# A change to a kernel

A Trainium2 kernel in Tile for eight cores. Each change is traced through the code before it is run; then its result is given, and at the end why.

## The inputs

From the reference program:

~~~python
D_MODEL = 1024
BATCH = 1
SEQ = 256
DEPTH = 2
M_HEADS = 4
M_HEAD_DIM = 128
M_WIDTH = M_HEADS * M_HEAD_DIM
M_CHUNK = 128
CONV_WIDTH = 4
A_HEADS = 8
A_HEAD_DIM = 64
A_WIDTH = A_HEADS * A_HEAD_DIM
MOBA_BLOCK = 256
MOBA_TOPK = 3
Q_CHUNK = 16
REL_BUCKETS = 32
REL_MAX_DIST = 1024
D_FF_DENSE = 2816
N_EXPERTS = 8
TOP_K = 2
D_FF_EXPERT = 3584
N_DENSE = (DEPTH + 1) // 2
N_MOE = DEPTH // 2
EPS = 1e-6
IN_SIZES = (M_WIDTH, M_WIDTH, M_WIDTH, M_WIDTH, M_HEADS, M_HEADS, A_WIDTH, A_WIDTH, A_WIDTH, D_MODEL, D_MODEL)
IN_WIDTH = sum(IN_SIZES)
kernel_name = 'hybrid_mlstm_moba_moe_block'
_drawn_inputs = setup_float32
def setup_float32(seed: int = 0) -> dict:
    key = jax.random.key(0)
    ks = jax.random.split(key, 24)
    f32 = jnp.float32
    def w(k, shape, fan_in):
        return jax.random.normal(k, shape, f32) * (fan_in ** -0.5)
    def gain(k, shape):
        return 1.0 + 0.05 * jax.random.normal(k, shape, f32)
    return {
        'x': jax.random.normal(ks[0], (BATCH, SEQ, D_MODEL), f32),
        'rel_bias': 0.1 * jax.random.normal(ks[1], (REL_BUCKETS, A_HEADS), f32),
        'mix_norm_g': gain(ks[2], (DEPTH, D_MODEL)),
        'w_in': w(ks[3], (DEPTH, D_MODEL, IN_WIDTH), D_MODEL),
        'conv_w': w(ks[4], (DEPTH, CONV_WIDTH, 2 * M_WIDTH), CONV_WIDTH),
        'conv_b': 0.02 * jax.random.normal(ks[5], (DEPTH, 2 * M_WIDTH), f32),
        'igate_b': 0.1 * jax.random.normal(ks[6], (DEPTH, M_HEADS), f32),
        'fgate_b': 3.0 + 3.0 * jax.random.uniform(ks[7], (DEPTH, M_HEADS), f32),
        'mlstm_norm_g': gain(ks[8], (DEPTH, M_WIDTH)),
        'q_norm_g': gain(ks[9], (DEPTH, A_HEAD_DIM)),
        'k_norm_g': gain(ks[10], (DEPTH, A_HEAD_DIM)),
        'w_branch_a': w(ks[11], (DEPTH, M_WIDTH, D_MODEL), M_WIDTH),
        'w_branch_b': w(ks[12], (DEPTH, A_WIDTH, D_MODEL), A_WIDTH),
        'w_out': w(ks[13], (DEPTH, D_MODEL, D_MODEL), D_MODEL),
        'ffn_norm_g': gain(ks[14], (DEPTH, D_MODEL)),
        'dense_w_gate': w(ks[15], (N_DENSE, D_MODEL, D_FF_DENSE), D_MODEL),
        'dense_w_up': w(ks[16], (N_DENSE, D_MODEL, D_FF_DENSE), D_MODEL),
        'dense_w_down': w(ks[17], (N_DENSE, D_FF_DENSE, D_MODEL), D_FF_DENSE),
        'router_w': w(ks[18], (N_MOE, D_MODEL, N_EXPERTS), D_MODEL),
        'expert_w_gate': w(ks[19], (N_MOE, N_EXPERTS, D_MODEL, D_FF_EXPERT), D_MODEL),
        'expert_w_up': w(ks[20], (N_MOE, N_EXPERTS, D_MODEL, D_FF_EXPERT), D_MODEL),
        'expert_w_down': w(ks[21], (N_MOE, N_EXPERTS, D_FF_EXPERT, D_MODEL), D_FF_EXPERT),
    }
def setup_float32(seed=0):
    import zlib
    import numpy as np
    out = dict(_drawn_inputs(seed))
    spreads = {}
    factors = {'igate_b': 64.0, 'q_norm_g': 4.535, 'k_norm_g': 3.655}
    for name, (base, spread) in spreads.items():
        noise = np.random.default_rng([zlib.crc32(name.encode()), seed]).standard_normal(out[name].shape)
        drawn = base * np.exp(spread * noise) if base else spread * noise
        out[name] = jnp.asarray(drawn.astype(out[name].dtype))
    for name, factor in factors.items():
        out[name] = (out[name] * factor).astype(out[name].dtype)
    return out
def setup_inputs():
    return {k: jnp.asarray(v).astype(jnp.bfloat16) for k, v in setup_float32(0).items()}
~~~

## The kernel

This version passes the check below. Parts that the changes do not touch are left out, as marked.

~~~python
import math
import ml_dtypes
import numpy as np
import concourse.bass as bass
from concourse import mybir
BF = mybir.dt.bfloat16
F32 = mybir.dt.float32
I32 = mybir.dt.int32
U16 = mybir.dt.uint16
ALU = mybir.AluOpType
AF = mybir.ActivationFunctionType
AX = mybir.AxisListType
GROUPS = [list(range(8))]
EPS = 1e-6
CAP = 128
FE = 1792
DBG = None
def input_shard_spec():
    c8 = ("core_a", "core_b", "hbm")
    return {
        "rel_bias": (None, c8),
        "w_branch_a": (None, None, c8),
# ... lines 23 to 45 left out
def kernel(tc, ins, outs):
# ... lines 47 to 49 left out
    SYNC = mybir.DependencyInfo(mybir.DependencyClass.Sync, mybir.DependencyReason.DATA)
# ... lines 51 to 53 left out
    NSYNC = mybir.DependencyInfo(mybir.DependencyClass.NoSync, mybir.DependencyReason.DATA)
    gate = [None]
    def wload(dst, src):
        i = nc.sync.dma_start(out=dst, in_=src)
        if gate[0] is not None:
            tc.add_manual_dep(i.ins, gate[0].ins.name, SYNC, reason="load window")
            gate[0] = None
        return i
# ... lines 62 to 64 left out
    EN = mybir.EngineType
    order = tc.manual_schedule(engines={EN.PE, EN.Activation, EN.DVE, EN.SP})
    with wp_cm as wp, ap_cm as ap, pp_cm as pp, order:
        def at(name, shape, dt=F32, tag=None, bufs=1):
            return ap.tile(shape, dt, name=name, tag=tag or name, bufs=bufs)
        def ps(name, shape, dt=F32, tag="m", bufs=4):
            return pp.tile(shape, dt, name=name, tag=tag, bufs=bufs)
        win_a, win_b, win_st, wab, wout = [], [], [], [], []
        for l, (o1, o2) in enumerate(((0, 16384), (37888, 54272))):
            win_a.append(wp.tile([128, 8, 194], BF, name=f"wina{l}", offset=o1))
            win_b.append(wp.tile([128, 8, 256], BF, name=f"winb{l}", offset=o1 + 3104))
            win_st.append(wp.tile([128, 4, 8, 128], BF, name=f"wst{l}", offset=o1 + 7200))
            wab.append(wp.tile([128, 8, 128], BF, name=f"wab{l}", offset=o2))
            wout.append(wp.tile([128, 8, 128], BF, name=f"wout{l}", offset=o2 + 2048))
        wfg = wp.tile([128, 8, 352], BF, name="wfg", offset=20480)
        wfu = wp.tile([128, 8, 352], BF, name="wfu", offset=20480 + 5632)
        wfd = wp.tile([128, 3, 1024], BF, name="wfd", offset=20480 + 11264)
        xt = wp.tile([128, 2, 1024], BF, name="xt", offset=58368 + 4 * 16384)
        hb = wp.tile([128, 2, 1024], BF, name="hb", offset=58368 + 4 * 16384 + 4096)
        hT = wp.tile([128, 8, 256], BF, name="hT", offset=58368 + 4 * 16384 + 8192)
# ... lines 85 to 89 left out
        def load_a(l, part):
            wi = ins["w_in"][l].rearrange("(c p) f -> p c f", p=128)
            t = win_a[l]
            if part == 0:
                wload(t[:, :, 2:66], wi[:, :, bass.ds(2056 + pid * 64, 64)])
                wload(t[:, :, 66:130], wi[:, :, bass.ds(2568 + pid * 64, 64)])
            else:
                for g, base in ((0, 2048), (1, 2052)):
                    wload(t[:, :, g:1 + g], wi[:, :, bass.ds(base + pid // 2, 1)])
                wload(t[:, :, 130:194], wi[:, :, bass.ds(3080 + pid * 64, 64)])
        def load_st(l, t):
            wi = ins["w_in"][l].rearrange("(c p) f -> p c f", p=128)
            wload(win_st[l][:, t], wi[:, :, bass.ds((hd, hd + 512, 3592 + pid * 128, 4616 + pid * 128)[t], 128)])
        def load_b(l):
            wi = ins["w_in"][l].rearrange("(c p) f -> p c f", p=128)
            for i, c0 in enumerate((1024 + pid * 64, 1024 + oth, 1536 + pid * 64, 1536 + oth)):
                wload(win_b[l][:, :, i * 64:(i + 1) * 64], wi[:, :, bass.ds(c0, 64)])
        def load_branch(l):
            wload(wab[l][0:64], ins["w_branch_a"][l].rearrange("(r p) f -> p r f", p=64))
            wload(wab[l][64:128], ins["w_branch_b"][l].rearrange("(r p) f -> p r f", p=64))
            wload(wout[l][:], ins["w_out"][l].rearrange("(r p) f -> p r f", p=128))
# ... lines 111 to 124 left out
        def preload(func):
            nc.scalar.activation(out=junk[:], in_=onesf[:, 0:1], func=func)
# ... lines 127 to 129 left out
        U = at("U", [128, 128])
        nc.gpsimd.affine_select(out=U[:], in_=onesf[:], pattern=[[1, 128]], compare_op=ALU.is_ge, fill=0.0, base=0, channel_multiplier=-1)
        ident = at("ident", [128, 128], BF)
# ... lines 133 to 135 left out
        dgc = at("dgc", [128, 2, 2, 5, 128], BF)
# ... lines 137 to 162 left out
        def rsqrt_pow(o, i, n):
            nc.gpsimd.tensor_tensor(out=o, in0=i, in1=mhalf[:, 0:n], op=ALU.pow)
        def exchange(dst, src, pattern, kind):
            with tc.collective(replica_groups=GROUPS, shared_outs=[dst], sems=1) as cc:
                (recv,) = cc.sems
                inc = cc.remote_dma_broadcast_einops(dst, src, remote_sem=recv, **{kind: pattern})
                cc.wait_inc(recv, inc, acquire=[dst])
        def allgather(name, src, F, dt=BF):
            dst = at(name, [128, 8, F], dt, tag="ex", bufs=2)
            exchange(dst[:], src, "R p f -> S p R f", "repeat")
            return dst
# ... lines 174 to 177 left out
        hlo = wp.tile([128, 8, 256], BF, name="hlo", offset=58368 + 5 * 16384)
        ss0 = at("ss0", [128, 2])
        nc.scalar.activation(out=hb[:, 0, :], in_=xt[:, 0, :], func=AF.Square, accum_out=ss0[:, 0:1])
        def warm(n, w=None):
            if w is None:
                w = ps("warm", [128, 512])[:]
            for _ in range(n):
                nc.tensor.matmul(w, lhsT=ident[:], rhs=zer[:].to_broadcast([128, 512]), start=True, stop=True)
# ... lines 186 to 189 left out
        scr = nc.dram_tensor("bias_scr", [128 * 384], BF, kind="Internal")
# ... lines 191 to 233 left out
        def conv_diags(l, part=None):
            for t in range(2):
                for w in range(5):
                    j = 4 + 8 * t + 4 * l + w if w < 4 else 2 * t + l
                    if part is not None and part != (5 * t + w < 4):
                        continue
                    if part == 0:
                        nc.scalar.activation(out=dgc[:, l, t, w, :], in_=ident[:], func=AF.Copy, scale=cc_[:, j:j + 1])
                        continue
                    nc.vector.tensor_scalar(out=dgc[:, l, t, w, :], in0=ident[:], scalar1=cc_[:, j:j + 1], scalar2=None, op0=ALU.mult)
# ... lines 244 to 247 left out
        cf = at("cf", [128, 25])
        gqf = at("gqf", [64, 2])
        def params():
            rp = ps("rp", [128, 25], BF)
            nc.tensor.transpose(rp[:], Rr[:], ident[0:25, 0:25])
            nc.vector.tensor_copy(cf[:], rp[:])
            nc.vector.tensor_scalar(out=gqf[:], in0=cf[0:64, 21:23], scalar1=0.125, scalar2=None, op0=ALU.mult)
        maskp = at("maskp", [128, 128])
        nc.gpsimd.tensor_scalar(out=maskp[:], in0=U[:], scalar1=-1e30, scalar2=1e30, op0=ALU.mult, op1=ALU.add)
        iota1 = at("iota1", [128, 128], BF)
        nc.gpsimd.iota(iota1[:], pattern=[[1, 128]], base=1, channel_multiplier=0, allow_small_or_imprecise_dtypes=True)
        def bcast_cols(name, cols):
            dg = at(name + "d", [128, 2, 128], F32, tag="Mm")
            for h in range(2):
                nc.vector.tensor_scalar(out=dg[:, h, :], in0=identf[:], scalar1=cols[:, h:h + 1], scalar2=None, op0=ALU.mult)
            p = ps(name + "p", [128, 256])
            for h in range(2):
                nc.tensor.matmul(p[:, h * 128:(h + 1) * 128], lhsT=onesf[:], rhs=dg[:, h, :], start=True, stop=True)
            return p
        def row_scales(mst):
            rc = at("rc", [128, 2], F32, bufs=2)
            rsqrt_pow(rc[:], mst[:], 2)
            return rc
        def row_bcast(rc):
            p = bcast_cols("rb", rc)
            rbc = at("rbc", [128, 256], F32, bufs=1)
            nc.scalar.copy(rbc[:], p[:])
            return rbc
# ... lines 276 to 295 left out
        def mixer(l, hsrc, mst, rc, xT, lo=None, after_e1=None, after_e2=None, after_a=None):
# ... lines 297 to 340 left out
                zp = ps(f"zp{t}", [128, 256], tag="big", bufs=2)
# ... lines 342 to 360 left out
                cp = ps(f"cp{t}", [128, 256], tag="big", bufs=2)
# ... lines 362 to 371 left out
            M = at("M", [128, 256], F32, tag="t256b")
# ... lines 373 to 384 left out
            nc.vector.tensor_tensor(out=Mm[:], in0=M[:].rearrange("p (h t) -> p h t", h=2), in1=maskp[:].unsqueeze(1).to_broadcast([128, 2, 128]), op=ALU.add)
            nc.vector.scalar_tensor_tensor(out=qk2[:, 1, :], in0=th[1][:], scalar=1.0, in1=cps_[1][:], op0=ALU.add, op1=ALU.mult)
            wT = at("wTt", [128, 384], F32, tag="wT")
            nc.scalar.activation(out=wT[:, 128:256], in_=M[:, 128:256], func=AF.Exp, scale=-1.0, bias=uc[:, 0:1])
            nc.scalar.activation(out=qkT[:, 0, :], in_=qkp[:, 0, :], func=AF.Copy, scale=gqf[:, l:l + 1])
            nc.vector.tensor_scalar(out=qkT[:, 1, :], in0=qkp[:, 1, :], scalar1=cf[0:64, 23 + l:24 + l], scalar2=None, op0=ALU.mult)
            nc.scalar.activation(out=wT[:, 0:128], in_=Mm[:, 0, :], func=AF.Exp, scale=-1.0, bias=uc[:, 0:1])
            nc.scalar.activation(out=wT[:, 256:384], in_=Mm[:, 1, :], func=AF.Exp, scale=-1.0, bias=uc[:, 1:2])
            pb = ps("pb", [128, 2, 512], tag="tg", bufs=1)
            for k in range(4):
                nc.tensor.matmul(pb[:, 0, 0:256], lhsT=hsrc(k)[:, 0:128], rhs=wb[:, k, :], start=(k == 0), stop=False)
# ... lines 396 to 404 left out
            nc.tensor.matmul(lp[:, 0:128], lhsT=qkT[:, 0, 0:128], rhs=qkT[:, 1, 0:128], start=True, stop=False)
            nc.tensor.matmul(lp[:, 0:128], lhsT=ident[:], rhs=Bm[:, 128:256], start=False, stop=True)
            nc.tensor.matmul(lp[:, 128:384], lhsT=qkT[:, 0, 128:256], rhs=qkT[:, 1, :], start=True, stop=False)
            nc.tensor.matmul(lp[:, 128:384], lhsT=ident[:], rhs=Bm[:], start=False, stop=True)
            vaug = at("vaug", [128, 2, 129], BF)
            so = at("so", [128, 2, 128], F32)
            nc.vector.memset(vaug[:, :, 128:129], 1.0)
            rch = at("rch", [128, 2])
            nc.vector.tensor_scalar(out=rch[:], in0=rc[:], scalar1=0.5, scalar2=None, op0=ALU.mult)
            nc.scalar.activation(out=vaug[:, 0, 0:128], in_=pb[:, 0, 0:128], func=AF.Copy, scale=rc[:, 0:1])
            for k in range(8):
                nc.tensor.matmul(pb[:, 1, 0:256], lhsT=hsrc(k)[:, 128:256], rhs=wb[:, k, :], start=(k == 0), stop=(k == 7))
# ... lines 417 to 421 left out
            P = at("P", [128, 384], BF)
            sm = at("sm", [128, 2])
            nc.scalar.activation(out=P[:, 0:128], in_=lp[:, 0:128], func=AF.Exp, bias=nmax[:, 0:1], accum_out=sm[:, 0:1])
            nc.scalar.activation(out=P[:, 128:384], in_=lp[:, 128:384], func=AF.Exp, bias=nmax[:, 1:2], accum_out=sm[:, 1:2])
            nc.scalar.activation(out=vaug[:, 1, 0:128], in_=pb[:, 1, 0:128], func=AF.Copy, scale=rc[:, 1:2])
            rsm = at("rsm", [128, 2])
            nc.vector.reciprocal(rsm[:], sm[:])
            nc.vector.tensor_scalar(out=P[:, 0:128], in0=P[:, 0:128], scalar1=rsm[:, 0:1], scalar2=None, op0=ALU.mult)
            nc.vector.tensor_scalar(out=P[:, 128:384], in0=P[:, 128:384], scalar1=rsm[:, 1:2], scalar2=None, op0=ALU.mult)
            for h in range(2):
                nc.scalar.activation(out=so[:, h, :], in_=pb[:, h, 128:256], func=AF.Tanh, scale=rch[:, h:h + 1])
            npn = ps("npn", [128, 2, 129])
            nc.tensor.matmul(npn[:, 0, :], lhsT=pT[:, 0:128], rhs=vaug[:, 0, :], start=True, stop=True)
# ... lines 435 to 437 left out
            for b in range(3):
                nc.tensor.transpose(ptp[:, b * 128:(b + 1) * 128], P[:, b * 128:(b + 1) * 128], ident[:])
            gp = [ps(f"gp{t}", [128, 256], tag="big", bufs=2) for t in range(2)]
            def gmm(t, ks):
                for k in ks:
                    nc.tensor.matmul(gp[t][:], lhsT=st[:, 2 + t, k, :], rhs=hsrc(k), start=(k == 0), stop=(k == 7))
            gmm(0, range(3))
            warm(1)
            mt = at("mt", [128, 2])
            nc.vector.tensor_add(mt[:], Fc[:], mp[:])
            emt = at("emt", [128, 2])
            nc.scalar.activation(out=emt[:], in_=mt[:], func=AF.Exp, scale=-1.0)
            w2 = at("w2", [128, 2, 128], F32, tag="t256a")
            nc.vector.scalar_tensor_tensor(out=w2[:], in0=so[:], scalar=1.0, in1=npn[:, :, 0:128], op0=ALU.add, op1=ALU.mult)
            ssh = at("ssh", [128, 2])
            hsq = at("hsq", [128, 2, 128], F32, tag="t256b")
            nc.scalar.activation(out=hsq[:, 0, :], in_=w2[:, 0, :], func=AF.Square, accum_out=ssh[:, 0:1])
            nc.vector.scalar_tensor_tensor(out=hsq[:, 1, :], in0=w2[:, 1, :], scalar=1.0, in1=w2[:, 1, :], op0=ALU.mult, op1=ALU.mult, accum_out=ssh[:, 1:2])
            PT = at("PT", [128, 384], BF)
# ... lines 457 to 461 left out
            gmm(0, range(3, 8))
            warm(2)
            den = at("den", [128, 2])
            nc.vector.tensor_tensor(out=den[:], in0=npn[:, :, 128], in1=emt[:], op=ALU.max)
            nc.vector.scalar_tensor_tensor(out=den[:], in0=npn[:, :, 128], scalar=-1.0, in1=den[:], op0=ALU.mult, op1=ALU.max)
            nc.vector.scalar_tensor_tensor(out=den[:], in0=den[:], scalar=4.0 * EPS, in1=den[:], op0=ALU.mult, op1=ALU.mult)
            msh = at("msh", [128, 2])
            nc.vector.scalar_tensor_tensor(out=msh[:], in0=ssh[:], scalar=1.0 / 128, in1=den[:], op0=ALU.mult, op1=ALU.add)
            rsh = at("rsh", [128, 2])
            rsqrt_pow(rsh[:], msh[:], 2)
            nc.scalar.copy(mine[64:128, :], op[64:128, :])
            ha = at("ha", [128, 2, 64], F32)
            for h in range(2):
                nc.vector.tensor_scalar(out=ha[:, h, :], in0=w2[:, h, 0:64], scalar1=rsh[:, h:h + 1], scalar2=None, op0=ALU.mult)
            htp = ps("htp", [64, 256])
            for h in range(2):
                nc.tensor.transpose(htp[:, h * 128:(h + 1) * 128], ha[:, h, :], identf[:])
            gate[0] = nc.vector.tensor_scalar(out=mine[0:64, :], in0=htp[:], scalar1=cf[0:64, 19 + l:20 + l], scalar2=None, op0=ALU.mult)
            dbg(f"mine{l}", mine[:])
            ev = allgather("ev1", mine[:], 256)
            sg = at("sg", [128, 2, 256], F32)
            for t in range(2):
                if t:
                    gmm(1, range(8))
                nc.vector.tensor_tensor(out=sg[:, t, :], in0=gp[t][:], in1=rbc[:], op=ALU.mult)
                nc.scalar.activation(out=sg[:, t, :], in_=sg[:, t, :], func=AF.Tanh, scale=0.5)
                nc.gpsimd.tensor_scalar(out=sg[:, t, :], in0=sg[:, t, :], scalar1=0.5, scalar2=0.5, op0=ALU.mult, op1=ALU.add)
            if after_e1:
                after_e1()
            warm(4)
            yab = ps("yab", [128, 2, 512], tag="tg", bufs=1)
            ya, yb = yab[:, 0, 0:256], yab[:, 1, 0:256]
            for r in range(8):
# ... lines 495 to 503 left out
            ev = allgather("ev2", ym[:], 256)
            warm(8)
            if after_e2:
                after_e2()
# ... lines 508 to 512 left out
            dbg(f"xmix{l}", xn[:])
            return xn
        def reduce_parts(recv, tag="m"):
            p = ps("rsum", [128, 256])
            for r in range(8):
                nc.tensor.matmul(p[:], lhsT=ident[:], rhs=recv[:, r, :], start=(r == 0), stop=(r == 7))
            return p
        xT = at("xT", [128, 256], F32, bufs=2)
        gu_off = [58368 + 16384 * g for g in range(5)] + [0, 16384]
        dn_off = [37888, 46080, 140288, 148480, 58368, 66560, 74752]
        def plain(dst, src):
            nc.sync.dma_start(out=dst, in_=src)
        def gu_half(t, g, q, ld):
            for s, nm in enumerate(("expert_w_gate", "expert_w_up")):
                c0 = 0
                while c0 < 512:
                    e, col = divmod(g * 512 + c0, FE)
                    n = min(512 - c0, FE - col)
                    ld(t[:, s, 4 * q:4 * q + 4, c0:c0 + n], ins[nm][0, e].rearrange("(c p) f -> p c f", p=128)[:, 4 * q:4 * q + 4, col:col + n])
                    c0 += n
        def load_gu(g, ld=None):
            t = wp.tile([128, 2, 8, 512], BF, name=f"gu{g}", offset=gu_off[g])
            for q in range(2):
                gu_half(t, g, q, ld or wload)
            return t
        def load_dn(g, ld=None):
            ld = ld or wload
            t = wp.tile([128, 4, 1024], BF, name=f"dn{g}", offset=dn_off[g])
            for q in range(2):
                e, r0 = divmod(g * 512 + q * 256, FE)
                ld(t[:, 2 * q:2 * q + 2, :], ins["expert_w_down"][0, e][r0:r0 + 256, :].rearrange("(c p) f -> p c f", p=128))
            return t
        gu_t, d_t = [], []
        halves = {}
        def half_gu(g, q):
            if q == 0:
                halves[g] = wp.tile([128, 2, 8, 512], BF, name=f"gu{g}", offset=gu_off[g])
            gu_half(halves[g], g, q, wload)
            if q:
                gu_t.append(halves[g])
        half_gu(0, 0)
        def own_x():
            xtp = ps("xtp", [128, 256], BF)
            for h in range(2):
                nc.tensor.transpose(xtp[:, h * 128:(h + 1) * 128], xs[:, h, :], ident[:])
            nc.vector.tensor_copy(xT[:], xtp[:])
        def w1():
            own_x()
            half_gu(0, 1)
        rw = at("rw", [128, 8])
        def w2():
            half_gu(1, 0)
            conv_diags(1)
            nc.vector.tensor_copy(rw[:], rwb[:])
        def w3():
            load_a(1, 0)
            load_a(1, 1)
            load_st(1, 0)
            load_st(1, 1)
            load_b(1)
            load_st(1, 2)
            load_st(1, 3)
# ... lines 575 to 577 left out
        def ffn_mm(f):
            M_ = 128 if f < 2 else 96
            g = ps("gu", [128, 256], tag="big", bufs=2)
            u = ps("u", [128, 256])
            for o, w in ((g, wfg), (u, wfu)):
                for k in range(8):
                    nc.tensor.matmul(o[0:M_], lhsT=w[:, k, f * 128:f * 128 + M_], rhs=ev[:, k, 0:256].bitcast(BF), start=(k == 0), stop=(k == 7))
            return g, u
        def ffn_gs(f, g):
            M_ = 128 if f < 2 else 96
            gs = at("gs", [128, 256], F32, tag=("t256a", "thq", "wT")[f])
            nc.vector.tensor_tensor(out=gs[0:M_], in0=g[0:M_], in1=rbc[0:M_], op=ALU.mult)
            th = at("thf", [128, 256], F32, tag=("t256b", "xb", "t256b")[f])
            nc.scalar.activation(out=th[0:M_], in_=gs[0:M_], func=AF.Tanh, scale=0.5)
            return gs, th
        def ffn_sc(f, gs):
            M_ = 128 if f < 2 else 96
            us = at("us", [128, 256], F32, tag=("Mm", "qkn", "Mm")[f])
            nc.vector.scalar_tensor_tensor(out=us[0:M_], in0=gs[0:M_], scalar=0.5, in1=rbc[0:M_], op0=ALU.mult, op1=ALU.mult)
            return us
        def ffn_us(f, u, us):
            M_ = 128 if f < 2 else 96
            nc.vector.tensor_tensor(out=us[0:M_], in0=u[0:M_], in1=us[0:M_], op=ALU.mult)
        def ffn_out(f, th, us):
            M_ = 128 if f < 2 else 96
            nc.vector.scalar_tensor_tensor(out=acts[0:M_, f, :], in0=th[0:M_], scalar=1.0, in1=us[0:M_], op0=ALU.add, op1=ALU.mult)
        g0, u0 = ffn_mm(0)
        rbc = row_bcast(rc)
# ... lines 606 to 618 left out
        ffn_out(2, th2, us2)
        a2 = at("a2", [128, 8, 256], BF, tag="a2")
        dps = {}
        def dp_mm(d, fs):
            if d not in dps:
                dps[d] = ps("dpt", [128, 256], tag="tg", bufs=1) if d == 3 else ps("dp", [128, 256])
            for f in fs:
                M_ = 128 if f < 2 else 96
                nc.tensor.matmul(dps[d][:], lhsT=wfd[0:M_, f, d * 128:(d + 1) * 128], rhs=acts[0:M_, f, :], start=(f == 0), stop=(f == 2))
        for d in range(4):
            dp_mm(d, (0, 1))
        for d in range(8):
            dp_mm(d, (2,) if d < 4 else (0, 1, 2))
            if d % 2:
                gate[0] = nc.scalar.activation(out=a2[:, d, :], in_=dps[d][:], func=AF.Copy)
            else:
                nc.vector.tensor_copy(a2[:, d, :], dps[d][:])
        rv = at("rv", [128, 8, 256], BF, tag="ex", bufs=2)
        exchange(rv[:], a2[:], "R P S F -> S P R F", "rearrange")
        load_branch(1)
        warm(8)
        p = reduce_parts(rv)
        warm(4)
        x2n = at("xT", [128, 256], F32, bufs=2)
        nc.vector.tensor_add(x2n[:], x1[:], p[:])
        dbg("xffn", x2n[:])
        def w5():
            half_gu(1, 1)
            gu_t.extend(load_gu(g) for g in (2, 3))
            half_gu(4, 0)
        def w6():
            half_gu(4, 1)
        def w7():
            half_gu(5, 0)
# ... lines 653 to 655 left out
        NL = 9
# ... lines 657 to 659 left out
        xgf = at("xgf", [128, 256], F32, tag="t256b")
        nc.vector.tensor_scalar(out=xgf[:], in0=x3[:], scalar1=cf[:, 18:19], scalar2=None, op0=ALU.mult)
        tp3 = ps("tp3", [128, 2, 128])
        for h in range(2):
            nc.tensor.transpose(tp3[:, h, :], x3[:, h * 128:(h + 1) * 128], identf[:])
        lgp = ps("lgp", [128, 2, NL])
        for h in range(2):
            nc.tensor.matmul(lgp[:, h, 0:8], lhsT=xgf[:, h * 128:(h + 1) * 128], rhs=rw[:], start=True, stop=True)
            nc.tensor.matmul(lgp[:, h, 8:9], lhsT=sq[:, h * 128:(h + 1) * 128], rhs=onesb[:, 0:1], start=True, stop=True)
        nc.scalar.copy(mm[:, 0:256].bitcast(BF), tp3[:].rearrange("p h d -> p (h d)"))
        gate[0] = nc.vector.tensor_copy(mm[:, 256:256 + 4 * NL].bitcast(F32), lgp[:].rearrange("p h e -> p (h e)"))
        em = wp.tile([128, 8, 256 + 4 * NL], U16, name="evM", offset=32768)
        exchange(em[:], mm[:], "R p f -> S p R f", "repeat")
        warm(9)
        half_gu(5, 1)
        gu_t.append(load_gu(6))
        d_t.extend(load_dn(g) for g in range(4))
        def gu_banks():
            return [ps(f"gum{i}", [128, 2, CAP], tag="big", bufs=2) for i in range(2)] + [ps(f"gum{i}", [128, 2, CAP]) for i in (2, 3)]
        def xp_banks():
            return [ps(f"xp{q}", [128, 4, CAP]) for q in range(2)]
        def xp_third():
            return ps("xp2", [128, 2, CAP], tag="tg", bufs=1)
        gumt0, xps0 = gu_banks(), xp_banks()
        for g in gumt0:
            nc.vector.memset(g[:], 0.0)
        Ub = at("Ub", [128, 128], BF)
# ... lines 687 to 689 left out
        ls = at("ls", [128, 2, NL])
        nc.vector.tensor_reduce(out=ls[:].rearrange("p h e -> p (h e)"), in_=em[:, :, 256:256 + 4 * NL].bitcast(F32).rearrange("p r e -> p e r"), axis=AX.X, op=ALU.add)
        msm = at("msm", [128, 2])
        nc.vector.tensor_scalar(out=msm[:], in0=ls[:, :, 8], scalar1=1.0 / 1024, scalar2=EPS, op0=ALU.mult, op1=ALU.add)
        rm = at("rm", [128, 2])
        rsqrt_pow(rm[:], msm[:], 2)
# ... lines 696 to 698 left out
        lo_ = at("lo_", [128, 2, 2, 8])
        nc.vector.tensor_tensor(out=lo_[:], in0=ls[:, :, 0:8].unsqueeze(2).to_broadcast([128, 2, 2, 8]), in1=ohe[:].unsqueeze(1).to_broadcast([128, 2, 2, 8]), op=ALU.mult)
        own_ = at("own", [128, 2, 2])
        nc.vector.tensor_reduce(out=own_[:], in_=lo_[:], axis=AX.X, op=ALU.add)
        own = own_[:]
        sel = selx[:, 2:6].rearrange("p (h e) -> p h e", h=2)
        nc.vector.tensor_tensor(out=sel, in0=own, in1=mx[:, :, 1:2].to_broadcast([128, 2, 2]), op=ALU.is_ge)
        cps = ps("cps", [128, 8], tag="tg", bufs=1)
        nc.tensor.matmul(cps[:, 0:4], lhsT=Ub[:], rhs=selx[:, 2:6], start=True, stop=False)
        nc.tensor.matmul(cps[:, 0:4], lhsT=onesb[:, 0:128], rhs=selx[:, 0:4], start=False, stop=True)
        nc.tensor.matmul(cps[:, 4:8], lhsT=onesb[:, 0:128], rhs=selx[:, 2:6], start=True, stop=True)
        warm(4, xps0[1][:].rearrange("p a b -> p (a b)"))
        dd = at("dd", [128, 2, 3])
        nc.vector.tensor_tensor(out=dd[:, :, 0:2], in0=own, in1=mx[:, :, 0:1].to_broadcast([128, 2, 2]), op=ALU.subtract)
        nc.vector.tensor_tensor(out=dd[:, :, 2], in0=mx[:, :, 1], in1=mx[:, :, 0], op=ALU.subtract)
        pos = at("pos", [128, 2, 2])
        nc.vector.tensor_tensor(out=pos[:], in0=cps[:, 0:4].rearrange("p (h e) -> p h e", h=2), in1=sel, op=ALU.mult)
        Gr = at("Gr", [128, 2, 2, CAP], BF, tag="zc")
        Gg = at("Gg", [128, 2, 2, CAP], BF, tag="qk2")
        def gather_mats(e, p_):
            for h in range(2):
                nc.vector.tensor_scalar(out=Gr[:, e, h, :], in0=iota1[:, 0:CAP], scalar1=p_[:, h, e:e + 1], scalar2=rm[:, h:h + 1], op0=ALU.is_equal, op1=ALU.mult)
        gather_mats(0, pos)
        cntf = at("cntf", [128, 2])
        nc.vector.tensor_reduce(out=cntf[:], in_=cps[:, 4:8].rearrange("p (h e) -> p e h", h=2), axis=AX.X, op=ALU.add)
        cnt = at("cnt", [128, 3], I32)
        nc.vector.tensor_scalar(out=cnt[:, 0:2], in0=cntf[:], scalar1=1.0, scalar2=float(CAP), op0=ALU.max, op1=ALU.min)
        gather_mats(1, pos)
        nc.vector.tensor_tensor(out=cnt[:, 2:3], in0=cntf[:, 0:1], in1=cntf[:, 1:2], op=ALU.max)
        dbg("lg", ls[:].rearrange("p h e -> p (h e)"))
        dbg("pos", pos[:].rearrange("p h e -> p (h e)"))
        a2 = at("a2m", [128, 8, 256], BF, tag="a2")
        gt = at("gt", [128, 2, 2])
        ddr = at("ddr", [128, 2, 3])
        nc.gpsimd.tensor_tensor(out=ddr[:], in0=dd[:], in1=rm[:].unsqueeze(2).to_broadcast([128, 2, 3]), op=ALU.mult)
        ee = at("ee", [128, 2, 3])
        nc.gpsimd.tensor_tensor(out=ee[:].rearrange("p h e -> p (h e)"), in0=ebase[:], in1=ddr[:].rearrange("p h e -> p (h e)"), op=ALU.pow)
        def gate_cols():
            gr = at("gr", [128, 2])
            nc.vector.tensor_scalar(out=gr[:], in0=ee[:, :, 2], scalar1=1.0, scalar2=None, op0=ALU.add)
            nc.vector.reciprocal(gr[:], gr[:])
            nc.vector.tensor_tensor(out=gt[:], in0=gr[:].unsqueeze(2).to_broadcast([128, 2, 2]), in1=ee[:, :, 0:2], op=ALU.mult)
        regs = []
        def load_count(e):
            nreg = nc.tensor.value_load(cnt[0:1, e:e + 1], min_val=1, max_val=CAP)
            shp = nc.tensor.shape_register(e)
            nc.tensor.move_shape([shp], [[(1, nreg)]])
            regs.append(shp)
        def expert_block(base):
            p_ = pos
            if base:
                p_ = at("pos2", [128, 2, 2])
                nc.vector.tensor_scalar(out=p_[:], in0=pos[:], scalar1=-float(base), scalar2=None, op0=ALU.add)
                for e in range(2):
                    gather_mats(e, p_)
            def dyn(e, v):
                return v if base else v.shape_from_register(regs[e])
            gumt = gu_banks() if base else gumt0
            xps = (xp_banks() if base else xps0) + [xp_third()]
            Xgs = wp.tile([128, 2, 8, CAP], BF, name="Xg", offset=54272)
            def gather(e):
                for q, (r0, n) in enumerate(((0, 4), (4, 2), (6, 2))):
                    xp = xps[q][:, 0:n, :]
                    for cc in range(n):
                        r = r0 + cc
                        for h in range(2):
                            nc.tensor.matmul(xp[:, cc, :], lhsT=em[:, r, h * 128:(h + 1) * 128].bitcast(BF), rhs=Gr[:, e, h, :], start=(h == 0), stop=(h == 1))
                    if q == 1:
                        for cc in range(n):
                            r = r0 + cc
                            nc.scalar.activation(out=Xgs[:, e, r, :], in_=xp[:, cc, :], func=AF.Copy, scale=cf[:, 8 + r:9 + r])
                    else:
                        nc.vector.tensor_tensor(out=Xgs[:, e, r0:r0 + n, :], in0=xp, in1=cf[:, 8 + r0:8 + r0 + n].unsqueeze(2).to_broadcast([128, n, CAP]), op=ALU.mult)
            gather(0)
            if not base:
                load_count(0)
                load_count(1)
            act = at("act", [128, 28, CAP], BF, tag="dgc")
            GT = at("GT", [128, 2, 256], BF)
            gts, dts = list(gu_t), list(d_t)
            if base:
                gts[0], gts[1] = load_gu(0, plain), load_gu(1, plain)
            for f in range(28):
                e = f // 14
                W = gts[f // 4]
                gu = gumt[f % 4]
                for t in range(2):
                    for k in range(8):
                        nc.tensor.matmul(dyn(e, gu[:, t, :]), lhsT=W[:, t, k, (f % 4) * 128:(f % 4 + 1) * 128], rhs=dyn(e, Xgs[:, e, k, :]), start=(k == 0), stop=(k == 7))
                th = at("thm", [128, CAP], F32, tag="thm", bufs=2)
                nc.scalar.activation(out=th[:], in_=gu[:, 0, :], func=AF.Tanh, scale=0.5)
                nc.vector.scalar_tensor_tensor(out=th[:], in0=th[:], scalar=1.0, in1=gu[:, 0, :], op0=ALU.add, op1=ALU.mult)
                nc.vector.tensor_tensor(out=act[:, f, :], in0=th[:], in1=gu[:, 1, :], op=ALU.mult)
                if f == 1:
                    gather(1)
                if f == 13:
                    if not base:
                        gate_cols()
                    for e2 in range(2):
                        for h in range(2):
                            nc.vector.tensor_scalar(out=Gg[:, e2, h, :], in0=iota1[:, 0:CAP], scalar1=p_[:, h, e2:e2 + 1], scalar2=gt[:, h, e2:e2 + 1], op0=ALU.is_equal, op1=ALU.mult)
                if f == 17:
                    ggp = ps("ggp", [128, 2, 256], BF, tag="tg", bufs=1)
                    for e2 in range(2):
                        for h in range(2):
                            nc.tensor.transpose(ggp[0:CAP, e2, h * 128:(h + 1) * 128], Gg[:, e2, h, :], ident[:])
                    nc.scalar.copy(GT[0:CAP], ggp[0:CAP])
                if f == 3:
                    dts += [load_dn(4, plain), load_dn(5, plain)]
                elif f == 7:
                    dts.append(load_dn(6, plain))
            def down_t(e, half, out_, f):
                for c in range(4):
                    d = 4 * half + c
                    nc.tensor.matmul(dyn(e, out_[:, c * 128:c * 128 + CAP]), lhsT=dts[f // 4][:, f % 4, d * 128:(d + 1) * 128], rhs=dyn(e, act[:, f, :]), start=False, stop=(f % 14 == 13 and c == 3))
            def zero(out_):
                nc.tensor.matmul(out_, lhsT=ident[:], rhs=zer[:].to_broadcast([128, 512]), start=True, stop=False)
            Y = [wp.tile([128, 1024], BF, name=f"Y{e}", offset=54272 + 2048 * e) for e in range(2)]
            Yt = [[at("Yt00", [128, 512], BF, tag="t256a"), at("Yt01", [128, 512], BF, tag="Mm")], [at("Yt10", [128, 512], BF, tag="t256b")]]
            cpn = {}
            def combine(e, n):
                for h in range(2):
                    if not e:
                        cpn[n, h] = ps(f"cpn{n}{h}", [128, 2, 256])
                    nc.tensor.matmul(cpn[n, h][:].rearrange("p a b -> p (a b)"), lhsT=GT[0:CAP, e, h * 128:(h + 1) * 128], rhs=Y[e][0:CAP, n * 512:(n + 1) * 512], start=(e == 0), stop=(e == 1))
                    if e:
                        dst = a2[:].rearrange("p (q h) d -> p h q d", h=2)[:, h, 2 * n:2 * n + 2, :]
                        if base:
                            nc.vector.tensor_tensor(out=dst, in0=dst, in1=cpn[n, h][:], op=ALU.add)
                        elif h:
                            nc.scalar.copy(dst, cpn[n, h][:])
                        else:
                            nc.vector.tensor_copy(dst, cpn[n, h][:])
            def quarter(e, h, v):
                nc.tensor.matmul(cpn[1, h][:, v, :], lhsT=GT[0:CAP, e, h * 128:(h + 1) * 128], rhs=Y[e][0:CAP, 512 + 256 * v:768 + 256 * v], start=(e == 0), stop=(e == 1))
            def combine_q(v):
                for h in range(2):
                    quarter(1, h, v)
                    dst, src = a2[:, 4 + 2 * v + h, :], cpn[1, h][:, v, :]
                    if base:
                        nc.vector.tensor_tensor(out=dst, in0=dst, in1=src, op=ALU.add)
                    elif h:
                        nc.scalar.copy(dst, src)
                    else:
                        nc.vector.tensor_copy(dst, src)
            def flip(e, half, pt):
                for c in range(4):
                    nc.tensor.transpose(pt[0:CAP, half, c * 128:(c + 1) * 128], Yt[e][half][:, c * 128:c * 128 + CAP], ident[:])
                if half:
                    nc.vector.tensor_copy(Y[e][0:CAP, 512:1024], pt[0:CAP, 1, 0:512])
                else:
                    nc.scalar.copy(Y[e][0:CAP, 0:512], pt[0:CAP, 0, 0:512])
            yt0 = ps("yt0", [128, 2, 512], tag="tg", bufs=1)
            for half in range(2):
                zero(yt0[:, half, :])
            for f in range(14):
                for half in range(2):
                    down_t(0, half, yt0[:, half, :], f)
            nc.scalar.activation(out=Yt[0][0][:], in_=yt0[:, 0, :], func=AF.Copy, scale=0.5)
            nc.vector.tensor_scalar(out=Yt[0][1][:], in0=yt0[:, 1, :], scalar1=0.5, scalar2=None, op0=ALU.mult)
            yt1 = ps("yt1", [128, 512], tag="big", bufs=2)
            zero(yt1[:])
            for f in range(14, 28):
                down_t(1, 0, yt1, f)
                if f == 20:
                    pt0 = ps("pt0", [128, 2, 1024], BF, tag="tg", bufs=1)
                    flip(0, 0, pt0)
                    flip(0, 1, pt0)
                elif f == 25:
                    combine(0, 0)
                    for h in range(2):
                        cpn[1, h] = ps(f"cpn1{h}", [128, 2, 256])
                        quarter(0, h, 0)
            nc.scalar.activation(out=Yt[1][0][:], in_=yt1[:], func=AF.Copy, scale=0.5)
            for v in range(2):
                yd = ps("yd", [128, 256], tag="big", bufs=2)
                d0 = 512 + 256 * v
                for f in range(14, 28):
                    nc.tensor.matmul(yd[0:CAP, :], lhsT=act[:, f, :], rhs=dts[f // 4][:, f % 4, d0:d0 + 256], start=(f == 14), stop=(f == 27))
                    if v == 0 and f == 23:
                        pt1 = ps("pt1", [128, 2, 1024], BF, tag="tg", bufs=1)
                        flip(1, 0, pt1)
                    elif v == 1 and f == 17:
                        combine(1, 0)
                    elif v == 1 and f == 22:
                        combine_q(0)
                        for h in range(2):
                            quarter(0, h, 1)
                if v:
                    nc.scalar.activation(out=Y[1][0:CAP, d0:d0 + 256], in_=yd[0:CAP, :], func=AF.Copy, scale=0.5)
                else:
                    nc.vector.tensor_scalar(out=Y[1][0:CAP, d0:d0 + 256], in0=yd[0:CAP, :], scalar1=0.5, scalar2=None, op0=ALU.mult)
            combine_q(1)
        expert_block(0)
        cnt_r = nc.values_load(cnt[0:1, 2:3], min_val=0, max_val=256)
        with tc.If(cnt_r > CAP):
            expert_block(CAP)
        rv = at("rv2", [128, 8, 256], BF, tag="ex", bufs=2)
        warm(8)
        exchange(rv[:], a2[:], "R P S F -> S P R F", "rearrange")
        p = reduce_parts(rv)
        fin = at("fin", [128, 256], BF, tag="mine", bufs=2)
        hsel = pidv % 2
        res = em[:, bass.ds((pidv // 2) * 2, 2), bass.ds(hsel * 128, 128)].bitcast(BF)
        nc.vector.tensor_tensor(out=fin[:].rearrange("p (r d) -> p r d", r=2), in0=p[:].rearrange("p (r d) -> p r d", r=2), in1=res, op=ALU.add)
        evf = allgather("evf", fin[:], 256)
        evv = evf[:].rearrange("p (q h) d -> p h q d", h=2)
        nc.sync.dma_start(out=out[0, 0:128, :].rearrange("p (q d) -> p q d", q=4), in_=evv[:, 0])
        nc.scalar.dma_start(out=out[0, 128:256, :].rearrange("p (q d) -> p q d", q=4), in_=evv[:, 1])
~~~

## The check

Each version is built for the chip and then run in the instruction-level simulator with its race detector on. The run must end, and the outputs must be finite and agree with the reference within bounds. A version can fail by a data race, a semaphore race, a deadlock, NaN or inf, wrong values, a read of memory that it has not written, or a refusal by the build. The simulator fills memory that was never written with NaN and refuses most reads of bytes that still belong to an earlier tile. Tile gives a tile its slot at its first write; tiles of one tag take their slots in the order in which the code first writes them, while other ready work may be reordered; a deadlock over slots is found when the kernel is built. The race detector takes semaphore waits and drains, with what follows from them, as order. Queue order serves between TensorE's matmuls and transposes, except in the row-tile case below; on another engine it does not order a compute instruction's write after an earlier compute instruction's read, whatever the distance. It also counts as data races, when nothing orders them, two engines on one PSUM bank and 32-partition quadrant, reads included; two matmuls from different row tiles of one tiling mode into one bank and quadrant; and two Pool instructions in which different Q7 cores both read or both write the same 16 partitions, the cores being counted from each operand's start partition. A wait on an engine's compute instruction covers its earlier compute instructions. Most reads of SBUF or PSUM bytes last written under another tensor's name are refused, padding included.

## Change 1, to the kernel above

~~~diff
--- before.py
+++ after.py
@@ -744,40 +744,42 @@
             shp = nc.tensor.shape_register(e)
             nc.tensor.move_shape([shp], [[(1, nreg)]])
             regs.append(shp)
-        def expert_block(base):
-            p_ = pos
-            if base:
-                p_ = at("pos2", [128, 2, 2])
-                nc.vector.tensor_scalar(out=p_[:], in0=pos[:], scalar1=-float(base), scalar2=None, op0=ALU.add)
-                for e in range(2):
-                    gather_mats(e, p_)
-            def dyn(e, v):
-                return v if base else v.shape_from_register(regs[e])
-            gumt = gu_banks() if base else gumt0
-            xps = (xp_banks() if base else xps0) + [xp_third()]
-            Xgs = wp.tile([128, 2, 8, CAP], BF, name="Xg", offset=54272)
-            def gather(e):
-                for q, (r0, n) in enumerate(((0, 4), (4, 2), (6, 2))):
-                    xp = xps[q][:, 0:n, :]
+        def gather(e, xps, Xgs):
+            for q, (r0, n) in enumerate(((0, 4), (4, 2), (6, 2))):
+                xp = xps[q][:, 0:n, :]
+                for cc in range(n):
+                    r = r0 + cc
+                    for h in range(2):
+                        nc.tensor.matmul(xp[:, cc, :], lhsT=em[:, r, h * 128:(h + 1) * 128].bitcast(BF), rhs=Gr[:, e, h, :], start=(h == 0), stop=(h == 1))
+                if q == 1:
                     for cc in range(n):
                         r = r0 + cc
-                        for h in range(2):
-                            nc.tensor.matmul(xp[:, cc, :], lhsT=em[:, r, h * 128:(h + 1) * 128].bitcast(BF), rhs=Gr[:, e, h, :], start=(h == 0), stop=(h == 1))
-                    if q == 1:
-                        for cc in range(n):
-                            r = r0 + cc
-                            nc.scalar.activation(out=Xgs[:, e, r, :], in_=xp[:, cc, :], func=AF.Copy, scale=cf[:, 8 + r:9 + r])
-                    else:
-                        nc.vector.tensor_tensor(out=Xgs[:, e, r0:r0 + n, :], in0=xp, in1=cf[:, 8 + r0:8 + r0 + n].unsqueeze(2).to_broadcast([128, n, CAP]), op=ALU.mult)
-            gather(0)
-            if not base:
-                load_count(0)
-                load_count(1)
-            act = at("act", [128, 28, CAP], BF, tag="dgc")
-            GT = at("GT", [128, 2, 256], BF)
-            gts, dts = list(gu_t), list(d_t)
-            if base:
-                gts[0], gts[1] = load_gu(0, plain), load_gu(1, plain)
+                        nc.scalar.activation(out=Xgs[:, e, r, :], in_=xp[:, cc, :], func=AF.Copy, scale=cf[:, 8 + r:9 + r])
+                else:
+                    nc.vector.tensor_tensor(out=Xgs[:, e, r0:r0 + n, :], in0=xp, in1=cf[:, 8 + r0:8 + r0 + n].unsqueeze(2).to_broadcast([128, n, CAP]), op=ALU.mult)
+        act = at("act", [128, 28, CAP], BF, tag="dgc")
+        GT = at("GT", [128, 2, 256], BF)
+        dts = list(d_t)
+        def scatter_mats(p_):
+            for e in range(2):
+                for h in range(2):
+                    nc.vector.tensor_scalar(out=Gg[:, e, h, :], in0=iota1[:, 0:CAP], scalar1=p_[:, h, e:e + 1], scalar2=gt[:, h, e:e + 1], op0=ALU.is_equal, op1=ALU.mult)
+        def scatter_t():
+            ggp = ps("ggp", [128, 2, 256], BF, tag="tg", bufs=1)
+            for e in range(2):
+                for h in range(2):
+                    nc.tensor.transpose(ggp[0:CAP, e, h * 128:(h + 1) * 128], Gg[:, e, h, :], ident[:])
+            nc.scalar.copy(GT[0:CAP], ggp[0:CAP])
+        def expert_block():
+            def dyn(e, v):
+                return v.shape_from_register(regs[e])
+            gumt = gumt0
+            xpb = xps0 + [xp_third()]
+            Xgs = wp.tile([128, 2, 8, CAP], BF, name="Xg", offset=54272)
+            gather(0, xpb, Xgs)
+            load_count(0)
+            load_count(1)
+            gts = list(gu_t)
             for f in range(28):
                 e = f // 14
                 W = gts[f // 4]
@@ -790,21 +792,14 @@
                 nc.vector.scalar_tensor_tensor(out=th[:], in0=th[:], scalar=1.0, in1=gu[:, 0, :], op0=ALU.add, op1=ALU.mult)
                 nc.vector.tensor_tensor(out=act[:, f, :], in0=th[:], in1=gu[:, 1, :], op=ALU.mult)
                 if f == 1:
-                    gather(1)
+                    gather(1, xpb, Xgs)
                 if f == 13:
-                    if not base:
-                        gate_cols()
-                    for e2 in range(2):
-                        for h in range(2):
-                            nc.vector.tensor_scalar(out=Gg[:, e2, h, :], in0=iota1[:, 0:CAP], scalar1=p_[:, h, e2:e2 + 1], scalar2=gt[:, h, e2:e2 + 1], op0=ALU.is_equal, op1=ALU.mult)
+                    gate_cols()
+                    scatter_mats(pos)
                 if f == 17:
-                    ggp = ps("ggp", [128, 2, 256], BF, tag="tg", bufs=1)
-                    for e2 in range(2):
-                        for h in range(2):
-                            nc.tensor.transpose(ggp[0:CAP, e2, h * 128:(h + 1) * 128], Gg[:, e2, h, :], ident[:])
-                    nc.scalar.copy(GT[0:CAP], ggp[0:CAP])
+                    scatter_t()
                 if f == 3:
-                    dts += [load_dn(4, plain), load_dn(5, plain)]
+                    dts.extend([load_dn(4, plain), load_dn(5, plain)])
                 elif f == 7:
                     dts.append(load_dn(6, plain))
             def down_t(e, half, out_, f):
@@ -823,9 +818,7 @@
                     nc.tensor.matmul(cpn[n, h][:].rearrange("p a b -> p (a b)"), lhsT=GT[0:CAP, e, h * 128:(h + 1) * 128], rhs=Y[e][0:CAP, n * 512:(n + 1) * 512], start=(e == 0), stop=(e == 1))
                     if e:
                         dst = a2[:].rearrange("p (q h) d -> p h q d", h=2)[:, h, 2 * n:2 * n + 2, :]
-                        if base:
-                            nc.vector.tensor_tensor(out=dst, in0=dst, in1=cpn[n, h][:], op=ALU.add)
-                        elif h:
+                        if h:
                             nc.scalar.copy(dst, cpn[n, h][:])
                         else:
                             nc.vector.tensor_copy(dst, cpn[n, h][:])
@@ -835,9 +828,7 @@
                 for h in range(2):
                     quarter(1, h, v)
                     dst, src = a2[:, 4 + 2 * v + h, :], cpn[1, h][:, v, :]
-                    if base:
-                        nc.vector.tensor_tensor(out=dst, in0=dst, in1=src, op=ALU.add)
-                    elif h:
+                    if h:
                         nc.scalar.copy(dst, src)
                     else:
                         nc.vector.tensor_copy(dst, src)
@@ -889,12 +880,58 @@
                 else:
                     nc.vector.tensor_scalar(out=Y[1][0:CAP, d0:d0 + 256], in0=yd[0:CAP, :], scalar1=0.5, scalar2=None, op0=ALU.mult)
             combine_q(1)
-        expert_block(0)
+            warm(4)
+        def overflow_block():
+            p2 = at("pos2", [128, 2, 2])
+            nc.vector.tensor_scalar(out=p2[:], in0=pos[:], scalar1=-float(CAP), scalar2=None, op0=ALU.add)
+            xpo = xp_banks() + [xp_third()]
+            Xgs = wp.tile([128, 2, 8, CAP], BF, name="Xgo", offset=54272)
+            for e in range(2):
+                gather_mats(e, p2)
+                gather(e, xpo, Xgs)
+            scatter_mats(p2)
+            scatter_t()
+            gts = [load_gu(0, plain), load_gu(1, plain)] + gu_t[2:]
+            for g in range(7):
+                for e, c0, n in ((0, 0, 256), (1, 256, 256)) if g == 3 else ((int(g > 3), 0, 512),):
+                    gu = [ps(f"go{t}", [128, 512], tag="big", bufs=2) for t in range(2)]
+                    for t in range(2):
+                        for k in range(8):
+                            nc.tensor.matmul(gu[t][0:CAP, 0:n], lhsT=Xgs[:, e, k, :], rhs=gts[g][:, t, k, c0:c0 + n], start=(k == 0), stop=(k == 7))
+                    th = at("tho", [128, 512], F32, tag="ex", bufs=2)
+                    nc.scalar.activation(out=th[0:CAP, 0:n], in_=gu[0][0:CAP, 0:n], func=AF.Tanh, scale=0.5)
+                    nc.vector.scalar_tensor_tensor(out=th[0:CAP, 0:n], in0=th[0:CAP, 0:n], scalar=1.0, in1=gu[0][0:CAP, 0:n], op0=ALU.add, op1=ALU.mult)
+                    ao = at("ao", [128, 512], BF, tag="ex", bufs=2)
+                    nc.vector.tensor_tensor(out=ao[0:CAP, 0:n], in0=th[0:CAP, 0:n], in1=gu[1][0:CAP, 0:n], op=ALU.mult)
+                    at_p = ps("aop", [128, 4, CAP], BF)
+                    f0 = 4 * g + c0 // 128
+                    for c in range(n // 128):
+                        nc.tensor.transpose(at_p[:, c, :], ao[0:CAP, c * 128:(c + 1) * 128], ident[0:CAP, 0:CAP])
+                    nc.vector.tensor_copy(act[:, f0:f0 + n // 128, :], at_p[:, 0:n // 128, :])
+                if g == 0:
+                    dts[4], dts[5] = load_dn(4, plain), load_dn(5, plain)
+                elif g == 1:
+                    dts[6] = load_dn(6, plain)
+            Y = [wp.tile([128, 1024], BF, name=f"Yo{e}", offset=54272 + 2048 * e) for e in range(2)]
+            for e in range(2):
+                yo = ps("yo", [128, 2, 512], tag="tg", bufs=1)
+                for n in range(2):
+                    for f in range(14 * e, 14 * e + 14):
+                        nc.tensor.matmul(yo[0:CAP, n, :], lhsT=act[:, f, :], rhs=dts[f // 4][:, f % 4, n * 512:(n + 1) * 512], start=(f % 14 == 0), stop=(f % 14 == 13))
+                nc.scalar.activation(out=Y[e][0:CAP].rearrange("p (n d) -> p n d", n=2), in_=yo[0:CAP], func=AF.Copy, scale=0.5)
+            for n in range(2):
+                for h in range(2):
+                    co = ps("co", [128, 2, 256])
+                    for e in range(2):
+                        nc.tensor.matmul(co[:].rearrange("p a b -> p (a b)"), lhsT=GT[0:CAP, e, h * 128:(h + 1) * 128], rhs=Y[e][0:CAP, n * 512:(n + 1) * 512], start=(e == 0), stop=(e == 1))
+                    dst = a2[:].rearrange("p (q h) d -> p h q d", h=2)[:, h, 2 * n:2 * n + 2, :]
+                    nc.vector.tensor_tensor(out=dst, in0=dst, in1=co[:], op=ALU.add)
+        expert_block()
         cnt_r = nc.values_load(cnt[0:1, 2:3], min_val=0, max_val=256)
         with tc.If(cnt_r > CAP):
-            expert_block(CAP)
+            overflow_block()
+        warm(6)
         rv = at("rv2", [128, 8, 256], BF, tag="ex", bufs=2)
-        warm(8)
         exchange(rv[:], a2[:], "R P S F -> S P R F", "rearrange")
         p = reduce_parts(rv)
         fin = at("fin", [128, 256], BF, tag="mine", bufs=2)
~~~

### Trace

1. Hunks in order.
 - Hunk 1: `gather` moves out and takes `xps` and `Xgs`. `act` (tag "dgc"), `GT` and `dts` move out, so both passes share them. `scatter_mats` and `scatter_t` are split out. `expert_block` loses `base`.
 - Hunk 2: calls replace inline code, and `dts +=` becomes `dts.extend`.
 - Hunks 3 and 4: the `base` branches of `combine` and `combine_q` go.
 - Hunk 5: `warm(4)` closes `expert_block`. A new `overflow_block` uses tags "m", "tg", "big", "ex" and "pos2", wp offsets 54272, 56320, 58368, 66560 and 74752, and new names `Xgo`, `Yo`, `go`, `tho`, `ao`, `aop`, `yo`, `co`. `warm(8)` becomes `warm(6)` before `rv`.

2. Python scoping. Would `dts` become an unbound local? `expert_block` only calls `dts.extend` and `dts.append`, and `overflow_block` assigns items, so both use the outer list. `dts = list(d_t)` follows `d_t.extend(load_dn(g) for g in range(4))`, so it holds 4 entries; f=3 gives 6 and f=7 gives 7. No `base` or `p_` is left in the printed `expert_block`. `gate_cols()` runs before `scatter_mats(pos)` as before, so `gt` has a writer. Scoping holds.

3. The normal pass. `gather(0, xpb, Xgs)` has r0,n of (0,4), (4,2), (6,2), unchanged, with xp0, xp1 and xp2. `load_count(0)` and `load_count(1)` still precede the first `shape_from_register`. Moving `at("act")` earlier in the text takes no slot, since a slot comes at the first write, still `act[:, 0, :]`. The `dgc` tile sharing that tag has earlier uses, and no later one is printed. Values are unchanged here.

4. `warm(4)` after `combine_q(1)`. It takes one "m" slot. The "m" tiles in order are gum2, gum3, xp0, xp1, cpn00, cpn01, cpn10, cpn11, warm. Could warm wait on something behind it? The cpn00 copy is issued in `combine(1, 0)` at v=1, f=17, and depends only on earlier matmuls. That slot frees without needing warm. `warm(6)` behaves alike: all earlier "m" owners have had their last access by then. The operands `ident` and `zer` were written long before.

5. Slots in `overflow_block`, PSUM. "m" holds 4 banks, "big" 2, and "tg" one two-bank tile: 8 banks. "m" runs xp0, xp1, then one `aop` (4·128·2 = 1024 bytes) per piece, then four `co` of 2 KiB. "tg" runs xp2, ggp, yo, yo. `ggp` follows the last `gather(1)` read of xp2 in code, and the second `yo` follows the ACT read of the first. "big" holds go0 and go1, each 512 fp32, exactly a bank. The next pair waits for the tanh and two DVE reads, which need only go0 and go1. No cycle is present.

6. Slots under "ex", 2 × 4160 bytes. `tho` is 2048 bytes and `ao` 1024, so the tag does not grow. On g=0, `tho` takes one slot and `ao` the other. On g=1, `tho` needs the first back, whose last reader is the DVE multiply that writes `ao`. `ao` then needs the second, whose readers are the previous transposes, already issued on PE. g=3 makes two pieces, g=6 one, eight pairs in all. The previous occupants, gathered mixer and FFN data, are read before the router; `em` sits in wp, not under "ex". The slots can free.

7. Does sharing "ex" with `rv2` let a peer write over `tho` or `ao`? A core with no overflow may reach `exchange(rv[:], a2[:], ...)` while another is inside the `If`. `exchange` opens `tc.collective(..., shared_outs=[dst], ...)`, and peers wait for a collective's ready signals. `rv2` gets its slot after the tiles in the `If`, so its ready signal must follow their release. The same protection already covers reuse between `ev1`, `ev2`, `rv` and `evf`. The detailed emission is not in the printed code; a fault cannot be built from it. The cost is a later ready signal.

8. wp overlaps. `Xgo` is 2·8·128·2 = 4096 bytes, 54272 to 58368, over the first pass's Y0 and Y1, last read in `combine_q(1)`, before the `If`. `Yo0` and `Yo1` cover the same range. Their first writes follow the `go` matmuls of g=6, the last readers of `Xgo`. All 16 slices of `Xgo` are written by `gather` before reading, under that name.

9. Weight reloads. New gu0 (58368 to 74752) and gu1 (74752 to 91136) overwrite the old dn4, dn5 and dn6, last read in the first pass. `gu_t[2:]` is gu2 to gu6, in the order filled by `w5`, `w6` and the later loads. gu5 at 0 and gu6 at 16384 end at 32768, where `em` starts. After g=0, dn4 and dn5 fill 58368 to 74752, where only gu0 lay, already consumed. After g=1, dn6 fills 74752 to 82944, over gu1, consumed. `dts[4..6]` then name the new tiles before `yo` reads them.

10. Overflow indices. `p2 = pos - 128`; unselected tokens get -128 and match no iota 1..128. Token 129 of an expert becomes 1. For g=0: e=0, n=512, f0=0. For g=3: (0, 0, 256) has f0=12 and (1, 256, 256) has f0=14; column 1536+256 = 1792 = FE, the expert boundary. For g=6: e=1, f0=24, slices 24 to 27. All 28 slices of `act` are written.

11. Shapes and arithmetic. `go` is tokens × features: lhsT `Xgs[:, e, k, :]` 128×128, rhs 128×n. The transpose puts features on partitions, which `act[:, f, :]` needs. `yo` contracts over features with rhs width 512, one bank per n, start at f%14 = 0 and stop at 13. (tanh+1)·g·u times 0.5 matches the first pass. The `co` contraction with GT rows of slots gives tokens; `dst` with q of 2n and 2n+1 agrees with `a2[:, 4 + 2 * v + h, :]` for n=1.

12. Operand legality. DVE operations have at most one PSUM tensor input: `th` with go0, `th` with go1, a2 with co. The `aop` transposes take bf16 to bf16, even runs. ACT reads `yo[0:CAP]` over its two banks after both groups stop. The Trainium skill's PSUM page says ScalarE and VectorE may read any dtype at an element-aligned address, which covers the bf16 `aop` read. All operands start at partition 0, so no row tiles differ.

13. Shared `act`, `GT`, `Gr` and `Gg` rewritten in the `If`. Their first-pass readers are TensorE instructions, and Tile tracks write-after-read on these tiles. `GT` is rewritten by ACT after `scatter_t`, with the old combines earlier. `a2` is updated in place by DVE after ACT wrote some of it, a tracked cross-engine dependency.

14. Weighing. No certain fault appears. The riskiest new access is `tho`/`ao` in the "ex" slots that `rv2` later receives remotely; `shared_outs=[dst]` closes it. Next come the weight reloads, closed by the order `if g == 0: dts[4], dts[5] = ...`. The first pass keeps its arithmetic, whether or not overflow occurs. The forecast is a pass, with some doubt left for slot reuse around the `If`.

Verdict before the run: it passes the check (chance of passing: 82 in 100).

### Result

The version passed the check.

## Why change 1 passed

A near version deadlocked:

~~~text
concourse.bass_interp.DeadlockException: Deadlock detected!
Tile Y0_1946 (needed by I-2103, InstTensorCopy from kernel.py::842) is waiting for a slot of tag 'offset=54272 bytes=2048 bufs=1 align_bytes=32' of pool 'wpool' (bufs=1); live tiles on the bytes of that tag's free slots: Xg_1295.
If tiles on the same bytes must be live at the same time, give one of them other bytes, for example with offset= or a larger ring window.
Core 0, ins I-2104, InstMatmult from kernel.py::838 deadlocked waiting for instruction I-2103, InstTensorCopy from kernel.py::842 to complete in instruction I-2104
[cut]
~~~

From that version to this one (the hunks that bear on the fault; one other is left out):

~~~diff
--- before.py
+++ after.py
@@ -745,6 +745,5 @@
             nc.tensor.move_shape([shp], [[(1, nreg)]])
             regs.append(shp)
-        Xgs = wp.tile([128, 2, 8, CAP], BF, name="Xg", offset=54272)
-        def gather(e, xps):
+        def gather(e, xps, Xgs):
             for q, (r0, n) in enumerate(((0, 4), (4, 2), (6, 2))):
                 xp = xps[q][:, 0:n, :]
@@ -762,5 +761,4 @@
         GT = at("GT", [128, 2, 256], BF)
         dts = list(d_t)
-        Y = []
         def scatter_mats(p_):
             for e in range(2):
@@ -778,5 +776,6 @@
             gumt = gumt0
             xpb = xps0 + [xp_third()]
-            gather(0, xpb)
+            Xgs = wp.tile([128, 2, 8, CAP], BF, name="Xg", offset=54272)
+            gather(0, xpb, Xgs)
             load_count(0)
             load_count(1)
@@ -810,5 +809,5 @@
             def zero(out_):
                 nc.tensor.matmul(out_, lhsT=ident[:], rhs=zer[:].to_broadcast([128, 512]), start=True, stop=False)
-            Y[:] = [wp.tile([128, 1024], BF, name=f"Y{e}", offset=54272 + 2048 * e) for e in range(2)]
+            Y = [wp.tile([128, 1024], BF, name=f"Y{e}", offset=54272 + 2048 * e) for e in range(2)]
             Yt = [[at("Yt00", [128, 512], BF, tag="t256a"), at("Yt01", [128, 512], BF, tag="Mm")], [at("Yt10", [128, 512], BF, tag="t256b")]]
             cpn = {}
@@ -887,7 +886,8 @@
             nc.vector.tensor_scalar(out=p2[:], in0=pos[:], scalar1=-float(CAP), scalar2=None, op0=ALU.add)
             xpo = xp_banks() + [xp_third()]
+            Xgs = wp.tile([128, 2, 8, CAP], BF, name="Xgo", offset=54272)
             for e in range(2):
                 gather_mats(e, p2)
-                gather(e, xpo)
+                gather(e, xpo, Xgs)
             scatter_mats(p2)
             scatter_t()
@@ -913,4 +913,5 @@
                 elif g == 1:
                     dts[6] = load_dn(6, plain)
+            Y = [wp.tile([128, 1024], BF, name=f"Yo{e}", offset=54272 + 2048 * e) for e in range(2)]
             for e in range(2):
                 yo = ps("yo", [128, 2, 512], tag="tg", bufs=1)
~~~

The place that could most easily break is wpool bytes 54272 to 58368. `Xg` (2·8·128·2 = 4096 bytes per partition) and `Y0`/`Y1` (2048 each) share them in the first pass, and the overflow pass needs them again.

The rule, as the message shows it, is that a tile cannot take bytes on which another tile is live. A tile is released only after all its accessors, those in a later `If` included.

The near version made one `Xg` for both passes. `gather(e, xpo)` in `overflow_block` was therefore still an accessor of it, so `Xg` stayed live while the first pass wanted to write `Y0`. That write, in `flip`, precedes the `If`, so the wait was circular: "live tiles on the bytes of that tag's free slots: Xg_1295". I-2103 is likely the first half's copy into `Y0`, and I-2104 a transpose behind it.

This version makes `Xg` inside `expert_block` and a separate `Xgo` inside `overflow_block`. `Xg` ends with the f=27 gate and up matmuls, before `Y0` is first written. Likewise `Y` and `Yo` are separate, so `Xgo` need not wait on a `Y` that a later block still uses; no run of that half alone is shown. Before the change, each `expert_block(base)` call made its own `Xg` and `Y`.

On a chip. No chip run of this version is shown, and a pass in the simulator leaves that open.

The trace in hindsight. The forecast was right. Step 8 decided it: it found `Xgo` on the bytes of `Y0` and `Y1`, placed its writes after `combine_q(1)`, and placed the `Yo` writes after the `go` matmuls of g=6. It did not state that one `Xg` shared by both passes would deadlock, and step 14 ranked `tho`/`ao` under "ex" as riskier. Step 4 lists `xp0` before `xp1`, but by first write `xp1` comes first, since `warm(4, xps0[1][:].rearrange("p a b -> p (a b)"))` writes it before `gather(0, xpb, Xgs)` writes `xp0`; its conclusion about `warm` does not change. Step 13 puts the rewrite of `GT` after `scatter_t`, while the copy is the last line inside it. Step 7 rested partly on collective emission that is not printed, as it said; the run settles only that the build and this simulation accept the reuse. The doubt over slots around the `If` is settled at build time.

To carry over. When one function is split into two passes that reuse fixed-offset bytes, check that each overlapping tile is created per pass. A tile shared with a later `If` stays live until that `If` ends, and blocks any other tile first written on those bytes in between.
